# A change to a kernel

A Trainium2 kernel in Tile for eight cores. Each change is traced through the code before it is run; then its result is given, and at the end why.

## The inputs

From the reference program:

~~~python
D_MODEL = 2048
BATCH = 1
SEQ = 512
DEPTH = 1
CTX_LEN = 256
GRID_W = 64
D_MIX = D_MODEL
GLA_HEADS = 4
GLA_DK = 128
GLA_DV = 256
GLA_KW = GLA_HEADS * GLA_DK
GLA_VW = GLA_HEADS * GLA_DV
GATE_RANK = 16
GATE_NORM = 16.0
CHUNK = 64
CONV_W = D_MIX - GLA_VW
CONV_K = 3
FFN_HIDDEN = -(-8 * D_MODEL // (3 * 256)) * 256
IN_COLS = 2 * GLA_KW + 2 * GLA_VW + 2 * GATE_RANK + 3 * CONV_W
EPS = 1e-6
kernel_name = "hymba_style_gla_shortconv_flow_block"
_drawn_inputs = setup_float32
def setup_float32(seed: int = 0) -> dict:
    key = jax.random.key(0)
    ks = jax.random.split(key, 24)
    nrm = lambda k, shape, s: jax.random.normal(k, shape, jnp.float32) * s
    D, L = D_MODEL, DEPTH
    return {
        "x": nrm(ks[0], (BATCH, SEQ, D), 1.0),
        "c": nrm(ks[1], (BATCH, D), 1.0),
        "ctx": nrm(ks[2], (BATCH, CTX_LEN, D), 1.0),
        "c_ctx": nrm(ks[3], (D,), 1.0),
        "w_mod": nrm(ks[4], (L, D, 6 * D), 0.5 * D ** -0.5),
        "b_mod": nrm(ks[5], (L, 6 * D), 0.01),
        "norm1_g": 1.0 + nrm(ks[6], (L, D), 0.05),
        "norm2_g": 1.0 + nrm(ks[7], (L, D), 0.05),
        "w_in": nrm(ks[8], (L, D, IN_COLS), D ** -0.5),
        "w_gate_f": nrm(ks[9], (L, GATE_RANK, GLA_KW), GATE_RANK ** -0.5),
        "b_gate_f": nrm(ks[10], (L, GLA_KW), 0.1),
        "w_gate_b": nrm(ks[11], (L, GATE_RANK, GLA_KW), GATE_RANK ** -0.5),
        "b_gate_b": nrm(ks[12], (L, GLA_KW), 0.1),
        "gla_norm_g": 1.0 + nrm(ks[13], (L, GLA_DV), 0.05),
        "conv_w": nrm(ks[14], (L, CONV_K, CONV_W), CONV_K ** -0.5),
        "w_out": nrm(ks[15], (L, D_MIX, D), D_MIX ** -0.5),
        "w_ffn_gate": nrm(ks[16], (L, D, FFN_HIDDEN), D ** -0.5),
        "w_ffn_up": nrm(ks[17], (L, D, FFN_HIDDEN), D ** -0.5),
        "w_ffn_down": nrm(ks[18], (L, FFN_HIDDEN, D), FFN_HIDDEN ** -0.5),
        "final_g": 1.0 + nrm(ks[19], (D,), 0.05),
    }
def setup_float32(seed=0):
    import zlib
    import numpy as np
    out = dict(_drawn_inputs(seed))
    spreads = {}
    factors = {'ctx': 3.25,
     'c_ctx': 4.959,
     'b_mod': 3.826,
     'norm2_g': 3.762,
     'w_gate_f': 3.641,
     'b_gate_f': 8.0,
     'w_gate_b': 3.18,
     'b_gate_b': 8.0,
     'gla_norm_g': 7.403}
    for name, (base, spread) in spreads.items():
        noise = np.random.default_rng([zlib.crc32(name.encode()), seed]).standard_normal(out[name].shape)
        drawn = base * np.exp(spread * noise) if base else spread * noise
        out[name] = __import__('jax').numpy.asarray(drawn.astype(out[name].dtype))
    for name, factor in factors.items():
        out[name] = (out[name] * factor).astype(out[name].dtype)
    return out
def setup_inputs():
    return {k: jnp.asarray(v).astype(jnp.bfloat16) for k, v in setup_float32(0).items()}
~~~

## The kernel

This version passes the check below. Lines that stand in the diff are not repeated here, as marked.

~~~python
import concourse.bass as bass
from concourse import mybir
AX = ("core_a", "core_b", "hbm")
G = [list(range(8))]
ACT = mybir.ActivationFunctionType
ALU = mybir.AluOpType
BF = mybir.dt.bfloat16
F32 = mybir.dt.float32
D = 2048
EPS = 1e-6
def input_shard_spec():
    return {
        "norm1_g": (None, AX),
        "norm2_g": (None, AX),
        "w_gate_f": (None, None, ("core_a", "core_b")),
        "b_gate_f": (None, ("core_a", "core_b")),
        "w_gate_b": (None, None, ("core_a", "core_b")),
        "b_gate_b": (None, ("core_a", "core_b")),
        "gla_norm_g": (None, "hbm"),
        "conv_w": (None, None, AX),
        "w_out": (None, None, AX),
        "w_ffn_down": (None, None, AX),
        "final_g": (AX,),
    }
def kernel(tc, ins, outs):
    nc = tc.nc
    V, S, T, GP, SP = nc.vector, nc.scalar, nc.tensor, nc.gpsimd, nc.sync
    KB = 1024
    pid = SP.partition_id()
    pidg = GP.partition_id()
    from contextlib import ExitStack
    with ExitStack() as es:
        ar = es.enter_context(tc.sbuf_pool(name="arena", bufs=1))
        ps = es.enter_context(tc.psum_pool(name="psum", bufs=8))
        region = {"M": [172 * KB, 195 * KB], "E": [195 * KB, 208 * KB - 32], "L": [195 * KB, 208 * KB - 32],
                  "C": [24 * KB, 32 * KB + 512], "A": [122 * KB, 148 * KB], "Z": [97 * KB, 100 * KB]}
        placed = {}
        def at(off, shape, dt, name, bufs=None):
            return ar.tile(shape, dt, name=name, tag=name, offset=off, bufs=bufs)
        def sb(shape, dt, name, bufs=1, r="M"):
            if name not in placed:
                n = 1
                for v_ in shape[1:]:
                    n *= v_
                n *= 4 if dt == F32 else 2
                n = (n + 31) // 32 * 32 * bufs
                placed[name] = region[r][0]
                region[r][0] += n
                assert region[r][0] <= region[r][1], (name, r, region)
            return at(placed[name], shape, dt, name, bufs)
        def pt(shape, dt=F32, name="ps"):
            return ps.tile(shape, dt, name=name, tag="ps")
        x_d = ins["x"].rearrange("o (t p) d -> p (o t) d", p=128)
        ctx_d = ins["ctx"].rearrange("o (t p) d -> p (o t) d", p=128)
        wm_d = ins["w_mod"].rearrange("o (k p) (g c) -> p (o k) g c", p=128, g=6)
        wi_d = ins["w_in"].rearrange("o (k p) c -> p (o k) c", p=128)
        wo_d = ins["w_out"].rearrange("o (k p) c -> p (o k) c", p=128)
        wg_d = ins["w_ffn_gate"].rearrange("o (k p) c -> p (o k) c", p=128)
# ... lines 59 to 131 stand in the diff
        GP.affine_select(out=maskf[:], in_=maskf[:], compare_op=ALU.is_ge, fill=0.0, base=0,
                         pattern=[[1, 128]], channel_multiplier=-1)
        GP.memset(maskf[0:64, 64:128], 0.0)
        GP.memset(maskb[:], 1.0)
        GP.affine_select(out=maskb[:], in_=maskb[:], compare_op=ALU.is_ge, fill=0.0, base=0,
                         pattern=[[-1, 128]], channel_multiplier=1)
        GP.memset(maskb[64:128, 0:64], 0.0)
# ... lines 139 to 156 stand in the diff
        V.reciprocal(ce[:], ce[:])
        cs = sb([32, 128], BF, "cs", r="E")
        V.tensor_mul(cs[:], ce[:], crow[:])
        pc = pt([128, 32], BF)
        T.transpose(pc[:], cs[:], ident[0:32, 0:32])
        csT = sb([128, 2, 16], BF, "csT")
        V.tensor_copy(csT[:], pc[:].rearrange("p (w k) -> p w k", w=2))
        pv = pt([128, 22], BF)
        T.transpose(pv[:], vrow[:], ident[0:22, 0:22])
        vec = sb([128, 22], F32, "vec")
        V.tensor_copy(vec[:], pv[:])
        bsc1 = sb([128, 2], F32, "bsc1")
        V.tensor_scalar_add(bsc1[:], vec[:, 2:4], 1.0)
        bsc2 = sb([128, 2], F32, "bsc2")
        V.tensor_scalar_add(bsc2[:], vec[:, 8:10], 1.0)
        nbg = sb([128, 2], F32, "nbg")
        V.tensor_scalar_mul(nbg[:], vec[:, 16:18], -1.0)
        pm = [[pt([128, 2], name="pm") for i in range(2)] for g in range(2)]
        for k in range(16):
            for g in range(2):
                for i in range(2):
                    T.matmul(pm[g][i][:], lhsT=wA[:, k, g, i * 128 : i * 128 + 128], rhs=csT[:, :, k],
                             start=k == 0, stop=k == 15)
# ... lines 180 to 223 stand in the diff
            pl = pt([32, 128], BF)
            T.transpose(pl[:], lg[:], ident[:])
            V.tensor_copy(lT[:, t * 128 : t * 128 + 128], pl[:])
# ... lines 227 to 233 stand in the diff
        for d in range(2):
            base = (100 + 11 * d) * KB
            for nm, off, w in [("zc", 0, 768), ("L", 3, 768), ("cum", 6, 768), ("eq", 9, 512)]:
                gla[d][nm] = at(base + off * KB, [128, w], F32, f"{nm}{d}")
            gla[d]["nla"], gla[d]["dd"], gla[d]["ekd"] = gla[d]["L"], gla[d]["zc"], gla[d]["zc"]
            gla[d]["suf"] = gla[d]["L"]
            gla[d]["ek"] = gla[d]["cum"] if d == 0 else gla[d]["L"]
            gla[d]["dec"] = sb([128, 12], F32, f"dec{d}")
        def gates(seg):
            c0, n = SEG[seg]
            sl = slice(c0, c0 + n)
            ch = n // 64
            for d in range(2):
                g = gla[d]
                p = pt([128, n])
                T.matmul(p[:], lhsT=wgt[:, d, :], rhs=lT[:, sl], start=True, stop=True)
                V.tensor_scalar(g["zc"][:, sl], p[:], nbg[:, d : d + 1], 40.0, ALU.add, ALU.min)
                S.activation(g["zc"][:, sl], g["zc"][:, sl], ACT.Exp)
                S.activation(g["L"][:, sl], g["zc"][:, sl], ACT.Ln, bias=1.0)
                V.scalar_tensor_tensor(g["nla"][:, sl], p[:], nbg[:, d : d + 1], g["L"][:, sl], ALU.add, ALU.max)
                V.tensor_tensor_scan(g["cum"][:, sl], smask[:, 0:n], g["nla"][:, sl], 0.0, ALU.mult, ALU.add)
                cu = g["cum"][:, sl].rearrange("p (c t) -> p c t", t=64)
                dd = g["dd"][:, sl]
                ddc = dd.rearrange("p (c t) -> p c t", t=64)
                last = cu[:, :, 63:64]
                S.activation(g["dec"][:, c0 // 64 : c0 // 64 + ch], last.rearrange("p c o -> p (c o)"), ACT.Exp,
                             scale=-1.0 / 16)
                lastb = last.to_broadcast([128, ch, 64])
                if d == 0:
                    V.tensor_tensor(ddc, cu, lastb, ALU.subtract)
                    S.activation(g["ekd"][:, sl], dd, ACT.Exp, scale=1.0 / 16)
                    src = g["cum"]
                else:
                    GP.tensor_tensor(dd, g["cum"][:, sl], g["nla"][:, sl], ALU.subtract)
                    if seg == 0:
                        V.tensor_tensor(g["suf"][:, 0:512].rearrange("p (c t) -> p c t", t=64), lastb, ddc, ALU.subtract)
                    S.activation(g["ekd"][:, sl], dd, ACT.Exp, scale=-1.0 / 16)
                    src = g["suf"]
                if seg == 0:
                    S.activation(g["eq"][:], src[:, 0:512], ACT.Exp, scale=-1.0 / 16)
                    S.activation(g["ek"][:, 0:512], src[:, 0:512], ACT.Exp, scale=1.0 / 16)
        kT = sb([128, 768], BF, "kT", r="A")
        qT = sb([128, 512], BF, "qT", r="A")
        qe = [sb([128, 512], BF, f"qe{d}", r="A") for d in range(2)]
        ke = [sb([128, 512], BF, f"ke{d}", r="A") for d in range(2)]
        kd = [sb([128, 768], BF, f"kd{d}", r="A") for d in range(2)]
        kdt = [sb([128, 6, 128], BF, f"kdt{d}", r="A") for d in range(2)]
# ... lines 281 to 287 stand in the diff
            S.copy(kT[:, sl], p[:])
            for d in range(2):
# ... lines 290 to 295 stand in the diff
                    T.transpose(pk[:, t, :], kd[d][:, c0 + t * 128 : c0 + t * 128 + 128], ident[:])
                V.tensor_copy(kdt[d][:, c0 // 128 : c0 // 128 + nt, :], pk[:])
                for e in range(2):
                    dp = pt([128, nt, 128])
                    b = e * 64
                    for t in range(nt):
                        dsp[d][c0 // 64 + 2 * t + e] = dp[:, t, :]
                        T.matmul(dp[:, t, :], lhsT=kdt[d][b : b + 64, c0 // 128 + t, :],
                                 rhs=v_sb[b : b + 64, c0 // 128 + t, :], start=True, stop=True)
        state = [None, None]
        seqs = ([8, 9, 10, 11] + list(range(8)), [11, 10, 9, 8] + list(range(7, -1, -1)))
        def recur(steps):
            for n in steps:
                for d in range(2):
                    c = seqs[d][n]
                    st = state[d]
                    if n >= 4:
                        S.copy(sprev[d][:, c, :], st[:])
                    if n == 11:
                        continue
                    new = sb([128, 128], F32, f"st{d}", bufs=3, r="A")
                    if st is None:
                        V.tensor_copy(new[:], dsp[d][c])
# ... lines 319 to 342 stand in the diff
                T.matmul(psc[:, t, :], lhsT=ke[d][:, t * 128 : t * 128 + 128], rhs=qe[d][:, t * 128 : t * 128 + 128],
                         start=True, stop=True)
# ... lines 345 to 357 stand in the diff
            for t in range(4):
                T.matmul(po[:, t * 128 : t * 128 + 128], lhsT=v_sb[:, t, :], rhs=scm[d][:, t, :], start=first,
                         stop=False, skip_group_check=True)
                first = False
        for n in range(8):
            for d in range(2):
                c = n if d == 0 else 7 - n
                T.matmul(po[:, c * 64 : c * 64 + 64], lhsT=sprev[d][:, c, :], rhs=qe[d][:, c * 64 : c * 64 + 64],
# ... lines 366 to 390 stand in the diff
                         yv[:].rearrange("p r w -> p (r w)")[:, h * 256 : h * 256 + 256])
        mo = [at((156 + 4 * h) * KB, [128, 8, 256], BF, f"mo{h}") for h in range(2)]
        mc = [at((164 + 4 * h) * KB, [128, 8, 256], BF, f"mc{h}") for h in range(2)]
        oss8 = sb([8, 512], F32, "oss8")
        def bcast(cc, i, dst, src, pat="R p f -> S p R f"):
            n = cc.remote_dma_broadcast_einops(dst, src, remote_sem=cc.sems[i], repeat=pat)
            cc.wait_inc(cc.sems[i], n, acquire=[dst])
        sh2a = sb([128, 8, 2], F32, "sh2a")
        sh2o = sb([128, 2], F32, "sh2o")
        pr = pt([128, 6])
        for g in range(3):
            for i in range(2):
                for k in range(16):
                    T.matmul(pr[:, g * 2 + i : g * 2 + i + 1], lhsT=wm3[:, k, g, i * 128 : i * 128 + 128],
                             rhs=csT[:, 0, k : k + 1], start=k == 0, stop=k == 15)
        gt1 = sb([128, 2], F32, "gt1")
        V.tensor_add(gt1[:], pr[:, 0:2], vec[:, 4:6])
        V.tensor_add(sh2o[:], pr[:, 2:4], vec[:, 6:8])
        s2 = sb([128, 2], F32, "s2")
        V.tensor_add(s2[:], pr[:, 4:6], bsc2[:])
        V.tensor_mul(s2[:], s2[:], vec[:, 14:16])
        with tc.collective(replica_groups=G, shared_outs=[oss8[:], mo[0][:], mo[1][:], mc[0][:], mc[1][:], sh2a[:]],
                           sems=6) as cc:
            bcast(cc, 0, oss8[:], oss[:], "R p f -> S (R p) f")
            bcast(cc, 1, mo[0][:], og[0][:])
            bcast(cc, 2, mo[1][:], og[1][:])
# ... lines 417 to 442 stand in the diff
            for t in range(4):
                T.transpose(p[:, t * 128 : t * 128 + 128], xown[:, t, i * 128 : i * 128 + 128], ident[:])
            V.tensor_copy(xT[:, i, :], p[:])
        xn = [sb([128, 2, 256], F32, f"xn{h}") for h in range(2)]
        mm = [sb([128, 2, 256], BF, f"mm{h}") for h in range(2)]
        ssr = [sb([1, 256], F32, f"ssr{h}") for h in range(2)]
        ss8 = [sb([8, 256], F32, f"ss8{h}") for h in range(2)]
        mall = [at((68 + 8 * h) * KB, [128, 8, 2, 256], BF, f"mall{h}") for h in range(2)]
        h2 = [at((84 + 8 * h) * KB, [128, 16, 256], BF, f"h2{h}") for h in range(2)]
        h2t = [at((156 + 4 * h) * KB, [128, 16, 128], BF, f"h2t{h}") for h in range(2)]
        def outproj(h):
            hs = slice(h * 256, h * 256 + 256)
            for R in range(8):
                V.tensor_mul(mo[h][:, R, :], mo[h][:, R, :], rb[R // 2][:, hs])
            p1 = pt([1, 256])
# ... lines 458 to 466 stand in the diff
                S.activation(xsq[:], xn[h][:, i, :], ACT.Square)
                T.matmul(p1[:], lhsT=onesb[:, 0:1], rhs=xsq[:], start=i == 0, stop=i == 1)
            S.copy(ssr[h][:], p1[:])
        outproj(0)
        outproj(1)
        with tc.collective(replica_groups=G, shared_outs=[t[:] for t in ss8 + mall], sems=4) as cc:
            for h in range(2):
# ... lines 474 to 481 stand in the diff
        fgb = sb([128, 256], F32, "fgb")
        xtok = at(168 * KB, [128, 4, 256], F32, "xtok")
        def late_small():
            p = pt([128, 256])
            for k in range(16):
                T.matmul(p[:], lhsT=csB[:, k, :], rhs=wgt2[:, k, :], start=k == 0, stop=False)
            T.matmul(p[:], lhsT=onesb[0:1, :], rhs=rows[:, 0, :], start=False, stop=True)
            S.copy(gt2b[:], p[:])
            p = pt([128, 256])
            T.matmul(p[:], lhsT=onesb[0:1, :], rhs=rows[:, 1, :], start=True, stop=True)
            S.copy(fgb[:], p[:])
            for t in range(4):
                p = pt([128, 256])
                for i in range(2):
# ... lines 496 to 506 stand in the diff
                V.tensor_scalar_add(h2[h][:, k, :], h2[h][:, k, :], sh2a[:, R, i : i + 1])
            GP.tensor_copy(h2t[h][:], h2[h][:, :, bass.ds((pidg % 2) * 128, 128)])
        acto = [sb([128, 5, 256], BF, f"acto{h}", r="L") for h in range(2)]
        actt = [sb([128, 128], BF, f"actt{h}", r="L") for h in range(2)]
        acta = [at(22 * h * KB, [128, 8, 5, 256], BF, f"acta{h}") for h in range(2)]
        actx = [at((22 * h + 20) * KB, [128, 8, 128], BF, f"actx{h}") for h in range(2)]
        def glu(o, pg_, pu_, n):
            sg = sb([128, 256], BF, "sg", bufs=3, r="L")
            S.activation(sg[:, 0:n], pg_[:], ACT.Silu)
            V.tensor_mul(o, pu_[:], sg[:, 0:n])
        def ffn_up(h, js):
            pgs = {j: pt([128, 256]) for j in js}
            pus = {j: pt([128, 256]) for j in js}
            for k in range(16):
                for j in js:
                    T.matmul(pgs[j][:], lhsT=wgm[:, k, j * 128 : j * 128 + 128], rhs=h2[h][:, k, :], start=k == 0, stop=k == 15)
                    T.matmul(pus[j][:], lhsT=wum[:, k, j * 128 : j * 128 + 128], rhs=h2[h][:, k, :], start=k == 0, stop=k == 15)
            for j in js:
                glu(acto[h][:, j, :], pgs[j], pus[j], 256)
        def ffn_tail(h):
            pg_, pu_ = pt([128, 128]), pt([128, 128])
            for k in range(16):
# ... lines 529 to 535 stand in the diff
        ffn_up(0, [4])
        ffn_tail(0)
        late_small()
        ffn_up(1, [0])
        ffn_up(1, [1])
        ffn_up(1, [2])
        ffn_up(1, [3])
        ffn_up(1, [4])
        ffn_tail(1)
        with tc.collective(replica_groups=G, shared_outs=[t[:] for t in acta + actx], sems=6) as cc:
            for h in range(2):
                bcast(cc, 3 * h, acta[h][:, :, 0:3, :], acto[h][:, 0:3, :], "R p j f -> S p R j f")
                bcast(cc, 3 * h + 1, acta[h][:, :, 3:5, :], acto[h][:, 3:5, :], "R p j f -> S p R j f")
                bcast(cc, 3 * h + 2, actx[h][:], actt[h][:])
        pay = [sb([128, 129], F32, f"pay{t}", r="L") for t in range(4)]
        yall = [at((100 + 5 * t) * KB, [128, 8, 129], F32, f"yall{t}") for t in range(4)]
        def down(t):
            h, ts = t // 2, slice((t % 2) * 128, (t % 2) * 128 + 128)
            p = pt([128, 256])
            n = 0
            for js in ([0, 1, 2], [3, 4]):
                for R in range(8):
                    for j in js:
                        T.matmul(p[:], lhsT=acta[h][:, R, j, ts], rhs=wd[:, R * 5 + j, :], start=n == 0, stop=False)
                        n += 1
            av = actx[h][:].rearrange("p (j e) t -> p j (e t)", e=2)
            for j in range(4):
                T.matmul(p[:], lhsT=av[:, j, ts], rhs=wd[:, 40 + j, :], start=False, stop=j == 3)
            y = sb([128, 256], F32, "y", bufs=2, r="L")
            V.tensor_mul(y[:], p[:], gt2b[:])
            V.tensor_add(y[:], y[:], xtok[:, t, :])
            V.tensor_mul(pay[t][:, 0:128].bitcast(BF), y[:], fgb[:])
            yj = sb([128, 256], BF, "yj", bufs=2, r="L")
            S.activation(yj[:], y[:], ACT.Square, accum_out=pay[t][:, 128:129])
        for t in range(4):
            down(t)
        with tc.collective(replica_groups=G, shared_outs=[t[:] for t in yall], sems=4) as cc:
            for t in range(4):
                bcast(cc, t, yall[t][:], pay[t][:])
        for t in range(4):
            r = sb([128, 1], F32, "rf", bufs=2)
            ssv = yall[t][:, :, 128:129].rearrange("p r o -> p (r o)")
            V.reduce_sum(r[:], ssv, axis=mybir.AxisListType.X)
            S.activation(r[:], r[:], ACT.Ln, scale=1.0 / D, bias=epsc[:])
            S.activation(r[:], r[:], ACT.Exp, scale=-0.5)
            ot = at((120 + 4 * t) * KB, [128, 8, 256], BF, f"ot{t}")
            V.tensor_scalar_mul(ot[:], yall[t][:].bitcast(BF)[:, :, 0:256], r[:])
            SP.dma_start(out=out_d[:, t, :], in_=ot[:].rearrange("p r c -> p (r c)"))
~~~

## The check

Each version is built for the chip and then run in the instruction-level simulator with its race detector on. The run must end, and the outputs must be finite and agree with the reference within bounds. A version can fail by a data race, a semaphore race, a deadlock, NaN or inf, wrong values, a read of memory that it has not written, or a refusal by the build. The simulator fills memory that was never written with NaN and refuses most reads of bytes that still belong to an earlier tile. Tile gives a tile its slot at its first write; tiles of one tag take their slots in the order in which the code first writes them, while other ready work may be reordered; a deadlock over slots is found when the kernel is built.

## Change 1, to the kernel above

~~~diff
--- before.py
+++ after.py
@@ -59,73 +59,58 @@
         wu_d = ins["w_ffn_up"].rearrange("o (k p) c -> p (o k) c", p=128)
         wd_d = ins["w_ffn_down"].rearrange("o (k p) c -> p (o k) c", p=128)
         out_d = outs[0].rearrange("o (t p) d -> p (o t) d", p=128)
+        hist = []
+        def ld(out, in_, after=None):
+            i = SP.dma_start(out=out, in_=in_)
+            if len(hist) >= 4:
+                tc.add_manual_dep(i.ins, hist[-4].ins.name, mybir.DependencyInfo(
+                    mybir.DependencyClass.Sync, mybir.DependencyReason.DATA), reason="window of loads")
+            if after is not None:
+                tc.add_manual_dep(i.ins, after.ins.name, mybir.DependencyInfo(
+                    mybir.DependencyClass.Sync, mybir.DependencyReason.DATA), reason="exchange first")
+            hist.append(i)
+            return i
+        S.preload_act_table_set("natural_log_exp_and_others")
+        wA = at(24 * KB, [128, 16, 2, 256], BF, "wA")
+        xr = at(40 * KB, [96, D], BF, "xr")
+        def load_wA(k0, k1):
+            for k in range(k0, k1, 4):
+                for g in range(2):
+                    SP.dma_start(out=wA[:, k : k + 4, g, :], in_=wm_d[:, k : k + 4, g, bass.ds(pid * 256, 256)])
+        SP.dma_start(out=xr[0:64, :], in_=ins["x"].rearrange("o t d -> (o t) d")[bass.ds(pid * 64, 64), :])
+        SP.dma_start(out=xr[64:96, :], in_=ins["ctx"].rearrange("o t d -> (o t) d")[bass.ds(pid * 32, 32), :])
+        load_wA(0, 8)
         crow = sb([32, 128], BF, "crow")
         SP.dma_start(out=crow[0:16, :], in_=ins["c"].rearrange("o (k q) -> (o k) q", q=128))
         SP.dma_start(out=crow[16:32, :], in_=ins["c_ctx"].rearrange("(k q) -> k q", q=128))
         vrow = sb([22, 128], BF, "vrow")
-        S.dma_start(out=vrow[12:14, :], in_=ins["norm1_g"].rearrange("o (i q) -> (o i) q", q=128))
-        S.dma_start(out=vrow[14:16, :], in_=ins["norm2_g"].rearrange("o (i q) -> (o i) q", q=128))
-        S.dma_start(out=vrow[16:17, :], in_=ins["b_gate_f"][:, :])
-        S.dma_start(out=vrow[17:18, :], in_=ins["b_gate_b"][:, :])
-        S.dma_start(out=vrow[18:19, :], in_=ins["gla_norm_g"][:, :])
-        S.dma_start(out=vrow[19:22, :], in_=ins["conv_w"].rearrange("o j c -> (o j) c"))
-        wgt = sb([32, 2, 128], BF, "wgt")
-        V.memset(wgt[:], 0.0)
-        S.dma_start(out=wgt[0:16, 0, :], in_=ins["w_gate_f"].rearrange("o r c -> (o r) c"))
-        S.dma_start(out=wgt[16:32, 1, :], in_=ins["w_gate_b"].rearrange("o r c -> (o r) c"))
-        SP.dma_start(
-            out=vrow[0:12, :].rearrange("(g i) q -> g i q", g=6) if False else vrow[0:12, :],
-            in_=ins["b_mod"].rearrange("o (g r i q) -> (o g) r i q", g=6, r=8, i=2)[:, bass.ds(pid, 1)].rearrange(
-                "g r i q -> (g r i) q"
-            )
-            if False
-            else ins["b_mod"].rearrange("o (g c) -> (o g) c", g=6)[:, bass.ds(pid * 256, 256)],
-        )
-        wA = at(24 * KB, [128, 16, 2, 256], BF, "wA")
-        for k in range(0, 16, 4):
-            for g in range(2):
-                SP.dma_start(out=wA[:, k : k + 4, g, :], in_=wm_d[:, k : k + 4, g, bass.ds(pid * 256, 256)])
-        xr = [at(i * 4 * KB, [128, D], BF, f"xr{i}") for i in range(6)]
+        SP.dma_start(out=vrow[0:12, :], in_=ins["b_mod"].rearrange("o (g c) -> (o g) c", g=6)[:, bass.ds(pid * 256, 256)])
+        load_wA(8, 16)
         w_in = {}
         wvg = at(68 * KB, [128, 16, 160], BF, "wvg")
+        hcol = (pid // 2) * 128
         def load_in(name, off, col):
             w_in[name] = at(off, [128, 16, 128], BF, "w_" + name)
-            for k in range(0, 16, 8):
-                SP.dma_start(out=w_in[name][:, k : k + 8, :], in_=wi_d[:, k : k + 8, bass.ds(col, 128)])
-        for t in range(2):
-            SP.dma_start(out=xr[t][:], in_=x_d[:, t, :])
-        SP.dma_start(out=wvg[:, :, 128:160], in_=wi_d[:, :, 3072:3104])
-        for k in range(0, 16, 8):
-            SP.dma_start(out=wvg[:, k : k + 8, 0:128], in_=wi_d[:, k : k + 8, bass.ds(pid * 128 + 1024, 128)])
-        for t in range(2, 4):
-            SP.dma_start(out=xr[t][:], in_=x_d[:, t, :])
-        hcol = (pid // 2) * 128
-        load_in("k", 73 * KB, hcol + 512)
-        for t in range(2):
-            SP.dma_start(out=xr[4 + t][:], in_=ctx_d[:, t, :])
-        load_in("q", 77 * KB, hcol)
-        load_in("g", 81 * KB, pid * 128 + 2048)
-        load_in("cc", 85 * KB, pid * 128 + 4128)
-        load_in("cx", 89 * KB, pid * 128 + 5152)
-        load_in("cb", 93 * KB, pid * 128 + 3104)
-        xown = sb([128, 4, 256], BF, "xown", r="E")
-        SP.dma_start(out=xown[:], in_=x_d[:, :, bass.ds(pid * 256, 256)])
-        rows = sb([1, 2, 256], BF, "rows")
-        SP.dma_start(out=rows[:, 0, :], in_=ins["b_mod"][:, bass.ds(pid * 256 + 5 * D, 256)])
-        SP.dma_start(out=rows[:, 1, :], in_=ins["final_g"].rearrange("(o c) -> o c", o=1))
-        wm3 = at(0, [128, 16, 3, 256], BF, "wm3")
-        for g in range(3):
-            for k in range(0, 16, 8):
-                SP.dma_start(out=wm3[:, k : k + 8, g, :], in_=wm_d[:, k : k + 8, 2 + g, bass.ds(pid * 256, 256)])
-        wout = at(148 * KB, [128, 16, 256], BF, "wout")
-        for k in range(0, 16, 8):
-            SP.dma_start(out=wout[:, k : k + 8, :], in_=wo_d[:, k : k + 8, :])
+            for k in range(0, 16, 4):
+                ld(w_in[name][:, k : k + 4, :], wi_d[:, k : k + 4, bass.ds(col, 128)])
         ident = sb([128, 128], BF, "ident")
         identf = sb([128, 128], F32, "identf")
         GP.memset(identf[:], 0.0)
         GP.affine_select(out=identf[:], in_=identf[:], compare_op=ALU.not_equal, fill=1.0, base=0,
                          pattern=[[-1, 128]], channel_multiplier=1)
         GP.tensor_copy(ident[:], identf[:])
+        epsc = sb([128, 1], F32, "epsc")
+        GP.memset(epsc[:], EPS)
+        GP.dma_start(out=vrow[12:14, :], in_=ins["norm1_g"].rearrange("o (i q) -> (o i) q", q=128))
+        GP.dma_start(out=vrow[14:16, :], in_=ins["norm2_g"].rearrange("o (i q) -> (o i) q", q=128))
+        GP.dma_start(out=vrow[16:17, :], in_=ins["b_gate_f"][:, :])
+        GP.dma_start(out=vrow[17:18, :], in_=ins["b_gate_b"][:, :])
+        GP.dma_start(out=vrow[18:19, :], in_=ins["gla_norm_g"][:, :])
+        GP.dma_start(out=vrow[19:22, :], in_=ins["conv_w"].rearrange("o j c -> (o j) c"))
+        wgt = sb([32, 2, 128], BF, "wgt")
+        V.memset(wgt[:], 0.0)
+        GP.dma_start(out=wgt[0:16, 0, :], in_=ins["w_gate_f"].rearrange("o r c -> (o r) c"))
+        GP.dma_start(out=wgt[16:32, 1, :], in_=ins["w_gate_b"].rearrange("o r c -> (o r) c"))
         maskf = sb([128, 128], F32, "maskf", r="E")
         maskb = sb([128, 128], F32, "maskb", r="E")
         GP.memset(maskf[:], 1.0)
@@ -139,18 +124,42 @@
         smask = sb([128, 512], F32, "smask", r="E")
         GP.memset(smask[:], 1.0)
         GP.memset(smask[:].rearrange("p (c t) -> p c t", t=64)[:, :, 0:1], 0.0)
-        epsc = sb([128, 1], F32, "epsc")
-        GP.memset(epsc[:], EPS)
         onesb = sb([128, 128], BF, "onesb")
         GP.memset(onesb[:], 1.0)
         ones8 = sb([8, 128], F32, "ones8")
         GP.memset(ones8[:], 1.0)
-        selh = sb([8, 4, 128], F32, "selh", r="E")
-        GP.memset(selh[:], 1.0)
-        GP.affine_select(out=selh[:], in_=selh[:], compare_op=ALU.is_ge, fill=0.0, base=0,
-                         pattern=[[-2, 4], [0, 128]], channel_multiplier=1)
-        GP.affine_select(out=selh[:], in_=selh[:], compare_op=ALU.is_ge, fill=0.0, base=1,
-                         pattern=[[2, 4], [0, 128]], channel_multiplier=-1)
+        sel4 = sb([8, 4], F32, "sel4")
+        GP.memset(sel4[:], 1.0)
+        GP.affine_select(out=sel4[:], in_=sel4[:], compare_op=ALU.is_ge, fill=0.0, base=0,
+                         pattern=[[-2, 4]], channel_multiplier=1)
+        GP.affine_select(out=sel4[:], in_=sel4[:], compare_op=ALU.is_ge, fill=0.0, base=1,
+                         pattern=[[2, 4]], channel_multiplier=-1)
+        bsel = sb([4, 4, 128], BF, "bsel", r="E")
+        GP.memset(bsel[:], 1.0)
+        GP.affine_select(out=bsel[:], in_=bsel[:], compare_op=ALU.is_equal, fill=0.0, base=0,
+                         pattern=[[-1, 4], [0, 128]], channel_multiplier=1)
+        hx = at(148 * KB, [128, 8, 16, 64], BF, "hx")
+        hc = at(164 * KB, [128, 8, 16, 32], BF, "hc")
+        ss = sb([96, 2], F32, "ss")
+        junk = at(100 * KB, [96, D], BF, "junk")
+        S.activation(junk[:], xr[:], ACT.Square, accum_out=ss[:, 0:1])
+        S.activation(ss[:, 0:1], ss[:, 0:1], ACT.Ln, scale=1.0 / D, bias=epsc[0:96, :])
+        S.activation(ss[:, 0:1], ss[:, 0:1], ACT.Exp, scale=-0.5)
+        diag = at(107 * KB, [96, 96], BF, "diag")
+        V.tensor_scalar_mul(diag[:], identf[0:96, 0:96], ss[:, 0:1])
+        hm = at(104 * KB, [128, 16, 64], BF, "hm")
+        hmc = at(106 * KB, [128, 16, 32], BF, "hmc")
+        phx = [pt([128, 8, 64]) for _ in range(2)]
+        phc = pt([128, 16, 32])
+        for k in range(16):
+            T.matmul(phx[k // 8][:, k % 8, :], lhsT=xr[0:64, k * 128 : k * 128 + 128], rhs=diag[0:64, 0:64],
+                     start=True, stop=True)
+        V.tensor_copy(hm[:, 0:8, :], phx[0][:])
+        S.copy(hm[:, 8:16, :], phx[1][:])
+        for k in range(16):
+            T.matmul(phc[:, k, :], lhsT=xr[64:96, k * 128 : k * 128 + 128], rhs=diag[64:96, 64:96],
+                     start=True, stop=True)
+        V.tensor_copy(hmc[:], phc[:])
         ce = sb([32, 128], F32, "ce", r="E")
         S.activation(ce[:], crow[:], ACT.Exp, scale=-1.0)
         V.tensor_scalar_add(ce[:], ce[:], 1.0)
@@ -180,44 +189,64 @@
         ab = sb([128, 2, 2, 2], F32, "ab")
         for i in range(2):
             V.tensor_scalar(ab[:, i, 0, :], pm[1][i][:], bsc1[:, i : i + 1], vec[:, 12 + i : 13 + i], ALU.add, ALU.mult)
-            V.tensor_scalar(ab[:, i, 1, :], pm[0][i][:], vec[:, i : i + 1], None, ALU.add)
-        aball = sb([128, 8, 8], F32, "aball")
-        with tc.collective(replica_groups=G, shared_outs=[aball[:]], sems=1) as cc:
-            n = cc.remote_dma_broadcast_einops(aball[:], ab[:].rearrange("p i k w -> p (i k w)"),
-                                               remote_sem=cc.sems[0], repeat="R p f -> S p R f")
-            cc.wait_inc(cc.sems[0], n, acquire=[aball[:]])
+            abl = V.tensor_scalar(ab[:, i, 1, :], pm[0][i][:], vec[:, i : i + 1], None, ALU.add)
+        aball = sb([128, 8, 2, 2, 2], F32, "aball")
+        ld(wvg[:, :, 128:160], wi_d[:, :, 3072:3104])
+        for k in range(0, 16, 4):
+            ld(wvg[:, k : k + 4, 0:128], wi_d[:, k : k + 4, bass.ds(pid * 128 + 1024, 128)], after=abl if k == 8 else None)
+        load_in("k", 73 * KB, hcol + 512)
+        load_in("q", 77 * KB, hcol)
+        load_in("g", 81 * KB, pid * 128 + 2048)
+        load_in("cc", 85 * KB, pid * 128 + 4128)
+        load_in("cx", 89 * KB, pid * 128 + 5152)
+        load_in("cb", 93 * KB, pid * 128 + 3104)
+        xown = sb([128, 4, 256], BF, "xown", r="E")
+        ld(xown[:], x_d[:, :, bass.ds(pid * 256, 256)])
+        rows = sb([1, 2, 256], BF, "rows")
+        ld(rows[:, 0, :], ins["b_mod"][:, bass.ds(pid * 256 + 5 * D, 256)])
+        ld(rows[:, 1, :], ins["final_g"].rearrange("(o c) -> o c", o=1))
+        wm3 = at(0, [128, 16, 3, 256], BF, "wm3")
+        wout = at(148 * KB, [128, 16, 256], BF, "wout")
+        for g in range(3):
+            for k in range(0, 16, 4):
+                ld(wm3[:, k : k + 4, g, :], wm_d[:, k : k + 4, 2 + g, bass.ds(pid * 256, 256)])
+        for k in range(0, 16, 4):
+            ld(wout[:, k : k + 4, :], wo_d[:, k : k + 4, :])
+        with tc.collective(replica_groups=G, shared_outs=[hx[:], hc[:], aball[:]], sems=4) as cc:
+            for half in range(2):
+                hsl = slice(half * 8, half * 8 + 8)
+                n = cc.remote_dma_broadcast_einops(hx[:, :, hsl, :], hm[:, hsl, :], remote_sem=cc.sems[half],
+                                                   repeat="R p k t -> S p R k t")
+                cc.wait_inc(cc.sems[half], n, acquire=[hx[:, :, hsl, :]])
+            n = cc.remote_dma_broadcast_einops(aball[:].rearrange("p r i k w -> p r (i k w)"),
+                                               ab[:].rearrange("p i k w -> p (i k w)"),
+                                               remote_sem=cc.sems[2], repeat="R p f -> S p R f")
+            cc.wait_inc(cc.sems[2], n, acquire=[aball[:]])
+            n = cc.remote_dma_broadcast_einops(hc[:], hmc[:], remote_sem=cc.sems[3], repeat="R p k t -> S p R k t")
+            cc.wait_inc(cc.sems[3], n, acquire=[hc[:]])
         hT = at(44 * KB, [128, 16, 768], BF, "hT")
-        junk = at(40 * KB, [128, D], BF, "junk")
-        rs = sb([128, 6], F32, "rs")
-        diag = {}
-        def stats(t):
-            ss = sb([128, 1], F32, "ss", bufs=3)
-            S.activation(junk[:], xr[t][:], ACT.Square, accum_out=ss[:])
-            S.activation(ss[:], ss[:], ACT.Ln, scale=1.0 / D, bias=epsc[:])
-            S.activation(ss[:], ss[:], ACT.Exp, scale=-0.5)
-            diag[t] = sb([128, 128], BF, f"diag{t}", r="A")
-            V.tensor_scalar_mul(diag[t][:], identf[:], ss[:])
-        def make_h(t0, w):
-            for t in (t0, t0 + 1):
-                stats(t)
+        for w, (src, c0, n) in enumerate(((hx, 0, 512), (hc, 512, 256))):
             for k in range(16):
                 R, i = divmod(k, 2)
-                p = pt([128, 256])
-                for j in range(2):
-                    T.matmul(p[:, j * 128 : j * 128 + 128], lhsT=xr[t0 + j][:, k * 128 : k * 128 + 128],
-                             rhs=diag[t0 + j][:], start=True, stop=True)
-                a, b = aball[:, R, i * 4 + w : i * 4 + w + 1], aball[:, R, i * 4 + 2 + w : i * 4 + 3 + w]
-                o = hT[:, k, t0 * 128 : t0 * 128 + 256]
-                if k % 3 == 2:
-                    S.activation(o, p[:], ACT.Identity, scale=a, bias=b)
+                o = hT[:, k, c0 : c0 + n].rearrange("p (r t) -> p r t", r=8)
+                a_, b_ = aball[:, R, i, 0, w : w + 1], aball[:, R, i, 1, w : w + 1]
+                if k % 4 == 3:
+                    S.activation(o, src[:, :, k, :], ACT.Identity, scale=a_, bias=b_)
                 else:
-                    V.tensor_scalar(o, p[:], a, b, ALU.mult, ALU.add)
+                    V.tensor_scalar(o, src[:, :, k, :], a_, b_, ALU.mult, ALU.add)
+        pw = pt([128, 512])
+        for i in range(10):
+            T.matmul(pw[:], lhsT=ident[:], rhs=hm[:, 0:8, :], start=True, stop=True)
+        def hrhs(c0, n, k):
+            return hT[:, k, c0 : c0 + n]
+        def hstat(t, k):
+            return hT[:, k, t * 128 : t * 128 + 128]
         v_sb = sb([128, 6, 128], BF, "v_sb", r="A")
         lT = sb([32, 768], BF, "lT", r="A")
         def proj_vg(t):
             p = pt([128, 160])
             for k in range(16):
-                T.matmul(p[:], lhsT=hT[:, k, t * 128 : t * 128 + 128], rhs=wvg[:, k, :], start=k == 0, stop=k == 15)
+                T.matmul(p[:], lhsT=hstat(t, k), rhs=wvg[:, k, :], start=k == 0, stop=k == 15)
             S.copy(v_sb[:, t, :], p[:, 0:128])
             lg = sb([128, 32], BF, "lg", bufs=2)
             V.tensor_scalar_mul(lg[:], p[:, 128:160], -1.0)
@@ -227,7 +256,7 @@
         def proj(name, c0, n):
             p = pt([128, n])
             for k in range(16):
-                T.matmul(p[:], lhsT=w_in[name][:, k, :], rhs=hT[:, k, c0 : c0 + n], start=k == 0, stop=k == 15)
+                T.matmul(p[:], lhsT=w_in[name][:, k, :], rhs=hrhs(c0, n, k), start=k == 0, stop=k == 15)
             return p
         SEG = [(0, 512), (512, 256)]
         gla = [dict() for _ in range(2)]
@@ -281,7 +310,7 @@
         sprev = [sb([128, 8, 128], BF, f"sprev{d}", r="A") for d in range(2)]
         scm = [sb([128, 4, 128], BF, f"scm{d}", r="A") for d in range(2)]
         dsp = [[None] * 12 for _ in range(2)]
-        def k_parts(seg):
+        def k_proj(seg):
             c0, n = SEG[seg]
             sl = slice(c0, c0 + n)
             p = proj("k", c0, n)
@@ -290,6 +319,9 @@
                 GP.tensor_mul(kd[d][:, sl], kT[:, sl], gla[d]["ekd"][:, sl])
                 if seg == 0:
                     V.tensor_mul(ke[d][:], kT[:, sl], gla[d]["ek"][:, 0:512])
+        def k_states(seg):
+            c0, n = SEG[seg]
+            for d in range(2):
                 nt = n // 128
                 pk = pt([128, nt, 128], BF)
                 for t in range(nt):
@@ -319,24 +351,24 @@
                     else:
                         V.scalar_tensor_tensor(new[:], st[:], gla[d]["dec"][:, c : c + 1], dsp[d][c], ALU.mult, ALU.add)
                     state[d] = new
-        make_h(0, 0)
-        for t in (0, 1):
-            proj_vg(t)
-        make_h(2, 0)
-        for t in (2, 3):
+        for t in range(4):
             proj_vg(t)
         gates(0)
-        make_h(4, 1)
+        k_proj(0)
         for t in (4, 5):
             proj_vg(t)
         gates(1)
-        k_parts(1)
-        recur(range(0, 4))
-        k_parts(0)
+        k_proj(1)
         pq = proj("q", 0, 512)
         S.mul(qT[:], pq[:], 128 ** -0.5)
         for d in range(2):
             V.tensor_mul(qe[d][:], qT[:], gla[d]["eq"][:])
+        k_states(1)
+        recur(range(0, 4))
+        pg = proj("g", 0, 512)
+        gs = sb([128, 512], F32, "gs", r="C")
+        S.activation(gs[:], pg[:], ACT.Silu)
+        k_states(0)
         for d in range(2):
             psc = pt([128, 4, 128])
             for t in range(4):
@@ -345,13 +377,17 @@
             m = (maskf, maskb)[d]
             V.tensor_tensor(scm[d][:], psc[:], m[:].unsqueeze(1).to_broadcast([128, 4, 128]), ALU.mult)
         recur(range(4, 12))
-        pg = proj("g", 0, 512)
-        ge = sb([128, 512], F32, "ge", r="C")
-        gs = sb([128, 512], F32, "gs", r="C")
-        S.activation(ge[:], pg[:], ACT.Exp, scale=-1.0)
-        V.tensor_scalar_add(ge[:], ge[:], 1.0)
-        V.reciprocal(ge[:], ge[:])
-        V.scalar_tensor_tensor(gs[:], pg[:], vec[:, 18:19], ge[:], ALU.mult, ALU.mult)
+        pcc = proj("cc", 0, 512)
+        ccs = sb([128, 512], F32, "ge", r="C")
+        S.copy(ccs[:], pcc[:])
+        pcx = proj("cx", 0, 512)
+        up = sb([128, 8, 66], F32, "up", r="C")
+        GP.memset(up[:], 0.0)
+        V.tensor_mul(up[:, :, 1:65], pcx[:].rearrange("p (r w) -> p r w", w=64), ccs[:].rearrange("p (r w) -> p r w", w=64))
+        yv = sb([128, 8, 64], F32, "yv", r="C")
+        S.mul(yv[:], up[:, :, 1:65], vec[:, 20:21])
+        V.scalar_tensor_tensor(yv[:], up[:, :, 0:64], vec[:, 19:20], yv[:], ALU.mult, ALU.add)
+        V.scalar_tensor_tensor(yv[:], up[:, :, 2:66], vec[:, 21:22], yv[:], ALU.mult, ALU.add)
         po = pt([128, 512])
         first = True
         for d in range(2):
@@ -366,25 +402,15 @@
                          start=False, stop=n == 7 and d == 1, skip_group_check=True)
         osq = sb([128, 512], BF, "osq", r="E")
         S.activation(osq[:], po[:], ACT.Square)
+        og = [sb([128, 256], BF, f"og{h}", r="E") for h in range(2)]
+        for h in range(2):
+            V.scalar_tensor_tensor(og[h][:], po[:, h * 256 : h * 256 + 256], vec[:, 18:19],
+                                   gs[:, h * 256 : h * 256 + 256], ALU.mult, ALU.mult)
+        pcb = proj("cb", 0, 512)
         pss = pt([1, 512])
         T.matmul(pss[:], lhsT=onesb[:, 0:1], rhs=osq[:], start=True, stop=True)
         oss = sb([1, 512], F32, "oss", r="E")
         S.copy(oss[:], pss[:])
-        og = [sb([128, 256], BF, f"og{h}", r="E") for h in range(2)]
-        for h in range(2):
-            V.tensor_mul(og[h][:], po[:, h * 256 : h * 256 + 256], gs[:, h * 256 : h * 256 + 256])
-        pcc = proj("cc", 0, 512)
-        ccs = sb([128, 512], F32, "ge", r="C")
-        S.copy(ccs[:], pcc[:])
-        pcx = proj("cx", 0, 512)
-        up = sb([128, 8, 66], F32, "up", r="C")
-        GP.memset(up[:], 0.0)
-        V.tensor_mul(up[:, :, 1:65], pcx[:].rearrange("p (r w) -> p r w", w=64), ccs[:].rearrange("p (r w) -> p r w", w=64))
-        yv = sb([128, 8, 64], F32, "yv", r="C")
-        S.mul(yv[:], up[:, :, 1:65], vec[:, 20:21])
-        V.scalar_tensor_tensor(yv[:], up[:, :, 0:64], vec[:, 19:20], yv[:], ALU.mult, ALU.add)
-        V.scalar_tensor_tensor(yv[:], up[:, :, 2:66], vec[:, 21:22], yv[:], ALU.mult, ALU.add)
-        pcb = proj("cb", 0, 512)
         yc = [sb([128, 256], BF, f"yc{h}", r="E") for h in range(2)]
         for h in range(2):
             V.tensor_mul(yc[h][:], pcb[:, h * 256 : h * 256 + 256],
@@ -417,26 +443,31 @@
             bcast(cc, 3, mc[0][:], yc[0][:])
             bcast(cc, 4, mc[1][:], yc[1][:])
             bcast(cc, 5, sh2a[:], sh2o[:])
+        p4 = pt([4, 512])
+        T.matmul(p4[:], lhsT=sel4[:], rhs=oss8[:], start=True, stop=True)
+        r4f = sb([4, 512], F32, "r4f", r="Z")
+        r4 = sb([4, 512], BF, "r4", r="Z")
+        S.activation(r4f[:], p4[:], ACT.Ln, scale=1.0 / 256, bias=epsc[0:4, :])
+        S.activation(r4[:], r4f[:], ACT.Exp, scale=-0.5)
         rb = []
         for h4 in range(4):
             p = pt([128, 512])
-            T.matmul(p[:], lhsT=selh[:, h4, :], rhs=oss8[:], start=True, stop=True)
-            r = at((33 + 2 * h4) * KB, [128, 512], F32, f"rb{h4}")
-            S.activation(r[:], p[:], ACT.Ln, scale=1.0 / 256, bias=epsc[:])
-            S.activation(r[:], r[:], ACT.Exp, scale=-0.5)
-            rb.append(r)
+            T.matmul(p[:], lhsT=bsel[:, h4, :], rhs=r4[:], start=True, stop=True)
+            rb.append(p)
         wgm = at(100 * KB, [128, 16, 640], BF, "wgm")
         wum = at(120 * KB, [128, 16, 640], BF, "wum")
         wgx = at(140 * KB, [128, 16, 128], BF, "wgx")
         wux = at(144 * KB, [128, 16, 128], BF, "wux")
-        for k in range(0, 16, 4):
-            SP.dma_start(out=wgm[:, k : k + 4, :], in_=wg_d[:, k : k + 4, bass.ds(pid * 640, 640)])
-            SP.dma_start(out=wum[:, k : k + 4, :], in_=wu_d[:, k : k + 4, bass.ds(pid * 640, 640)])
+        for c0, c1 in ((0, 384), (384, 640)):
+            for k in range(0, 16, 4):
+                ld(wgm[:, k : k + 4, c0:c1], wg_d[:, k : k + 4, bass.ds(pid * 640 + c0, c1 - c0)])
+                ld(wum[:, k : k + 4, c0:c1], wu_d[:, k : k + 4, bass.ds(pid * 640 + c0, c1 - c0)])
         for k in range(0, 16, 8):
-            SP.dma_start(out=wgx[:, k : k + 8, :], in_=wg_d[:, k : k + 8, bass.ds(hcol + 5120, 128)])
-            SP.dma_start(out=wux[:, k : k + 8, :], in_=wu_d[:, k : k + 8, bass.ds(hcol + 5120, 128)])
+            ld(wgx[:, k : k + 8, :], wg_d[:, k : k + 8, bass.ds(hcol + 5120, 128)])
+            ld(wux[:, k : k + 8, :], wu_d[:, k : k + 8, bass.ds(hcol + 5120, 128)])
         wgt2 = at(24 * KB, [128, 16, 256], BF, "wgt2")
-        SP.dma_start(out=wgt2[:], in_=wm_d[:, :, 5, bass.ds(pid * 256, 256)])
+        for k in range(0, 16, 8):
+            ld(wgt2[:, k : k + 8, :], wm_d[:, k : k + 8, 5, bass.ds(pid * 256, 256)])
         xT = at(66 * KB, [128, 2, 512], BF, "xT")
         for i in range(2):
             p = pt([128, 512], BF)
@@ -458,9 +489,9 @@
             for i in range(2):
                 p = pt([128, 256])
                 for R in range(8):
-                    T.matmul(p[:], lhsT=wout[:, 8 + R, i * 128 : i * 128 + 128], rhs=mc[h][:, R, :], start=R == 0, stop=False)
+                    T.matmul(p[:], lhsT=wout[:, R, i * 128 : i * 128 + 128], rhs=mo[h][:, R, :], start=R == 0, stop=False)
                 for R in range(8):
-                    T.matmul(p[:], lhsT=wout[:, R, i * 128 : i * 128 + 128], rhs=mo[h][:, R, :], start=False, stop=R == 7)
+                    T.matmul(p[:], lhsT=wout[:, 8 + R, i * 128 : i * 128 + 128], rhs=mc[h][:, R, :], start=False, stop=R == 7)
                 V.scalar_tensor_tensor(xn[h][:, i, :], p[:], gt1[:, i : i + 1], xT[:, i, hs], ALU.mult, ALU.add)
                 S.mul(mm[h][:, i, :], xn[h][:, i, :], s2[:, i : i + 1])
                 xsq = sb([128, 256], BF, "xsq", bufs=2)
@@ -474,8 +505,8 @@
                 bcast(cc, 2 * h, ss8[h][:], ssr[h][:], "R p f -> S (R p) f")
                 bcast(cc, 2 * h + 1, mall[h][:], mm[h][:], "R p i f -> S p R i f")
         wd = at(44 * KB, [128, 44, 256], BF, "wd")
-        for k in range(0, 44, 11):
-            SP.dma_start(out=wd[:, k : k + 11, :], in_=wd_d[:, k : k + 11, :])
+        for k in range(0, 44, 4):
+            ld(wd[:, k : k + 4, :], wd_d[:, k : k + 4, :])
         csB = at(164 * KB, [128, 16, 128], BF, "csB")
         V.tensor_copy(csB[:], csT[:, 0, :].unsqueeze(2).to_broadcast([128, 16, 128]))
         gt2b = sb([128, 256], F32, "gt2b")
@@ -496,11 +527,12 @@
                     T.transpose(p[:, i * 128 : i * 128 + 128], xn[t // 2][:, i, (t % 2) * 128 : (t % 2) * 128 + 128], identf[:])
                 S.copy(xtok[:, t, :], p[:])
         r2 = [sb([128, 256], F32, f"r2{h}") for h in range(2)]
-        def make_h2(h):
+        def make_r2(h):
             p = pt([128, 256])
             T.matmul(p[:], lhsT=ones8[:], rhs=ss8[h][:], start=True, stop=True)
             S.activation(r2[h][:], p[:], ACT.Ln, scale=1.0 / D, bias=epsc[:])
             S.activation(r2[h][:], r2[h][:], ACT.Exp, scale=-0.5)
+        def make_h2(h):
             for k in range(16):
                 R, i = divmod(k, 2)
                 V.tensor_mul(h2[h][:, k, :], mall[h][:, R, i, :], r2[h][:])
@@ -529,7 +561,9 @@
                 T.matmul(pg_[:], lhsT=wgx[:, k, :], rhs=h2t[h][:, k, :], start=k == 0, stop=k == 15)
                 T.matmul(pu_[:], lhsT=wux[:, k, :], rhs=h2t[h][:, k, :], start=k == 0, stop=k == 15)
             glu(actt[h][:], pg_, pu_, 128)
+        make_r2(0)
         make_h2(0)
+        make_r2(1)
         ffn_up(0, [0, 1, 2])
         make_h2(1)
         ffn_up(0, [3])
~~~

### Trace

1. Hunks, in order.
 - Loads: `ld` adds a window of four. `xr` becomes one [96, D] tile at 40 KB. Small loads move from ACT to the GpSimd queue.
 - Constants: `sel4` and `bsel` replace `selh`. New tiles are `hx` (148 KB), `hc` (164 KB), `junk`, `hm`, `hmc`, `diag`, and PSUM `phx`, `phc`.
 - Exchange: one collective carries `hx`, `hc`, `aball` on 4 semaphores. `wm3` and `wout` loads are written just before it.
 - `hT` is made from `hx`/`hc`; `pw` is a matmul filler.
 - `k_parts` splits into `k_proj` and `k_states`. The projections `g`, `cc`, `cx` move, and SiLU replaces the exp chain.
 - `rb` becomes four PSUM tiles fed by `r4`.
 - Weight loads are re-cut, the `outproj` order swaps, and `make_r2` splits off.

2. Normalization. `xr` rows 0–63 hold tokens pid·64 onward and rows 64–95 hold 32 context tokens. `junk` takes 4096 bytes at 100–104 KB, `hm` 2048 bytes at 104 KB, `hmc` 1024 at 106 KB, `diag` 192 at 107 KB. `epsc` is written before the Ln that reads `epsc[0:96, :]`. `ss[:, 1]` is never written and never read. For k=0 the product is `xr[0:64, 0:128]`ᵀ times `diag[0:64, 0:64]` into `phx[0][:, 0, :]`; k=8 goes to `phx[1][:, 0, :]`; k=15 to `phx[1][:, 7, :]`. Each `phx` is 8·64·4 = 2048 bytes, one bank. The context matmuls start both operands at partition 64.

3. Does `start=True` on every slice of one bank lose data? The Trainium skill's PSUM page says `first_mm` clears written-bits over the bank, not data. Each slice is one complete matmul with no later accumulation, so nothing is lost.

4. Exchange indices. `hx[:, R, k, t]` is token R·64+t, feature k·128+p. The write to `hT[:, k, 0:512]` viewed `(r t)` with r=8 puts it in column R·64+t; for `hc`, 256/8 = 32 matches. `aball[:, R, i, 0, w]` with `R, i = divmod(k, 2)`: k=0 gives (0,0), k=7 gives (3,1), k=15 gives (7,1). `ab[:, i, 0, :]` is the scale and `ab[:, i, 1, :]` the shift, used as `ALU.mult, ALU.add`. The four sends use `cc.sems[0]` to `cc.sems[3]`, each with its own `wait_inc`. No semaphore is shared.

5. Bytes at 148 KB. `hx` is 8·16·64·2 = 16384 bytes, 148–164 KB; `wout` is 8192 bytes, 148–156 KB. The `ld(wout...)` lines stand before the collective that first writes `hx`, although the `hx` tile call stands earlier. Since a slot is taken at the first write, can `wout` take the bytes first? If it did, `wout` would be held until `outproj`, which needs `hT`, which needs `hx`: a cycle.

6. When can the first `wout` load go? Loads count: index 0 is the gate slice, 1–4 the `wvg` quarters, 5–28 the six `load_in` weights, 29 `xown`, 30–31 `rows`, 32–43 `wm3`, 44–47 `wout`. Index 3 waits for `abl`. Index 44 waits on 40, then 36, 32, ... down to 0; index 47 goes 43, ..., 7, 3. So index 44's own chain does not contain index 3.

7. Correction to the comfort of the `abl` edge: residues 0, 1 and 2 of the window are not gated by it. Chain 44→40→…→0 is still eleven completed loads deep, each paying roughly 2 µs of completion by the skill's DMA page. `hx` needs the first two SP loads, one Square, small VectorE work and 16 short matmuls. The SP queue also issues the `xr` and `wA` loads before index 0. A scheduler that follows modelled readiness therefore reaches the `hx` write well before index 44. One that ranked the SP loads purely by written order would not. Nothing printed forces the second reading, since other ready work may be reordered and the edges are `Sync`. This remains possible, not shown.

8. Other overlaps. `wm3` fills 0–24 KB, now free. `wA` ends at 40 KB where `xr` begins, and `hT` is 44–68 KB. Region C: `gs`, `ge`, `up`, `yv` sum to 2048+2048+2112+2048 = 8256, under 8704. `r4f` and `r4` take 3072 bytes of Z, exactly its size; their last reader precedes the `h2[1]` writes in code order. `mo` at 156 KB and `mc` at 164 KB follow the reads of `hx` and `hc`.

9. Regions. E: 512+256+512+512+2048+1024+2048+1024+2048+1024+1024 = 12032 bytes, against 13280. M: up to `dec` 4480, `oss8` 6528, the small sets 6688, `xn` 10784, `mm` 12832, `ssr` 14880, `ss8` 16928, `xsq` 17952, `gt2b`, `fgb` 20000, `r2` 22048, `rf` 22112, under 23552. A loses the six `diag` tiles.

10. Gates and `k_proj`. `k_proj(0)` reads `ekd` and `ek` columns 0–511 after `gates(0)`. `gates(1)` touches columns 512–767 of the same tiles. Chunks 8–11 for `recur(range(0, 4))` come from `k_states(1)`, written just before it.

11. PSUM slots. `k_states(1)` holds 4 `dp` tiles, freed by `recur(0..3)`, which needs no later bank. Next in order come `pg`, `pk`, two `dp`, `pk`, two `dp`, two `psc`; `pg` is freed by SiLU, each `pk` by its copy. Four `dp` and two `psc` make six live. Later four `rb` stay until both `outproj` calls, plus `p1` and one `p`: six of eight. The early run `phx`, `phx`, `phc`, `pc`, `pv`, four `pm` is nine, but the first three are freed by copies that need nothing later. No cycle.

12. New operands. `sel4[p, j]` is 1 for p in {2j, 2j+1}, so `p4[j]` sums a head's two cores. `bsel[p, j, :]` is 1 for p=j, so `rb[j]` is row j of `r4` on all partitions. `V.tensor_mul(mo, mo, rb)` has one PSUM input. `scalar_tensor_tensor` for `og` reads PSUM `po` and SBUF `gs`. GpSimd touches only SBUF. `gs` no longer contains `vec[:, 18:19]`, which `og` now multiplies in.

13. `pw`: output [128, 512], moving operand `hm[:, 0:8, :]` of 8·64 = 512 elements. Both count 512 and `hm` is written. The result is never read. A builder that insisted on equal ranks would refuse; the skill does not say so.

14. Load re-cuts. `wgm` columns 0–383 and 384–639 cover 640. `wd` in steps of 4 covers 0–43 in 11 trips. `outproj` starts on `mo` with `start=R == 0` and stops on `mc` with `R == 7`. `make_r2(1)` comes before `make_h2(1)`.

15. Weighing. Data flow, indices, banks and space close. The riskiest access is the `hx` write over bytes `wout` also claims; the line that closes it is the window edge on `hist[-4]`, which leaves `wout` eleven loads deep. If the order came out the other way, the build would find a deadlock over slots. A pass is the likelier forecast.

Verdict before the run: it passes the check (chance of passing: 69 in 100).

### Result

The version deadlocked.

~~~text
concourse.bass_interp.DeadlockException: Deadlock detected!
Tile hx_164 (needed by I-366, InstRemoteDMABroadcastHostgenTriggerAnt from kernel.py::215) is waiting for a slot of tag 'hx' (without tag= or offset=, a tile's tag is its name) of pool 'arena' (bufs=1); live tiles on the bytes of that tag's free slots: wout_348.
If tiles on the same bytes must be live at the same time, give one of them other bytes, for example with offset= or a larger ring window.
Core 0, ins I-368, InstRemoteDMABroadcastHostgenTriggerAnt from kernel.py::218 deadlocked waiting for instruction I-366, InstRemoteDMABroadcastHostgenTriggerAnt from kernel.py::215 to complete in instruction I-368
Core 0, ins I-369, InstRemoteWaitInc from kernel.py::220 deadlocked waiting for instruction I-366, InstRemoteDMABroadcastHostgenTriggerAnt from kernel.py::215 to complete in instruction I-369
Core 0, ins I-369, InstRemoteWaitInc from kernel.py::220 deadlocked waiting for instruction I-368, InstRemoteDMABroadcastHostgenTriggerAnt from kernel.py::218 to complete in instruction I-369
Core 0, ins I-370, InstRemoteDMABroadcastHostgenTriggerAnt from kernel.py::218 deadlocked waiting for instruction I-366, InstRemoteDMABroadcastHostgenTriggerAnt from kernel.py::215 to complete in instruction I-370
Core 0, ins I-370, InstRemoteDMABroadcastHostgenTriggerAnt from kernel.py::218 deadlocked waiting for instruction I-369, InstRemoteWaitInc from kernel.py::220 to start in instruction I-370
Core 0, ins I-371, InstRemoteWaitInc from kernel.py::220 deadlocked waiting for instruction I-366, InstRemoteDMABroadcastHostgenTriggerAnt from kernel.py::215 to complete in instruction I-371
Core 0, ins I-371, InstRemoteWaitInc from kernel.py::220 deadlocked waiting for instruction I-370, InstRemoteDMABroadcastHostgenTriggerAnt from kernel.py::218 to complete in instruction I-371
[cut]
~~~

## Trying a fix

Step 5 found this cycle. The message's hx_164 is the tile at 148–164 KB; its first write, broadcast I-366, waits while wout_348 holds 148–156 KB. The first writes of overlapping tiles keep program order, so here the wout loads go behind the reads of hx; timing cannot help.

~~~diff
--- before.py
+++ after.py
@@ -211,6 +211,4 @@
             for k in range(0, 16, 4):
                 ld(wm3[:, k : k + 4, g, :], wm_d[:, k : k + 4, 2 + g, bass.ds(pid * 256, 256)])
-        for k in range(0, 16, 4):
-            ld(wout[:, k : k + 4, :], wo_d[:, k : k + 4, :])
         with tc.collective(replica_groups=G, shared_outs=[hx[:], hc[:], aball[:]], sems=4) as cc:
             for half in range(2):
@@ -235,4 +233,6 @@
                 else:
                     V.tensor_scalar(o, src[:, :, k, :], a_, b_, ALU.mult, ALU.add)
+        for k in range(0, 16, 4):
+            ld(wout[:, k : k + 4, :], wo_d[:, k : k + 4, :])
         pw = pt([128, 512])
         for i in range(10):
~~~

The first write of wout now follows every read of hx in program order, and those reads need nothing from wout. The load window still points back to wm3, and later SP loads wait behind wout without feeding hx. The other placed tiles keep a usable order, and PSUM peaks stay within eight banks. The remaining risk is a race or a value fault in the moved projections or the new exchange, which the deadlock hid. Chance of passing: 85 in 100.

The patched version passed the check.

The run confirms that the four `wout` loads, once written behind the reads of `hx`, no longer form the cycle, and it shows no second fault. The patch cures the fault; the patched version was not run on a chip. While `hx` and `wout` share bytes, the `wout` loads cannot run beside the exchange of `hx` in any order. Giving one of the two tiles other bytes, as the message suggests, was not tried, and no other hunk was tested alone.

## Why change 1 failed

Tiles placed by offset on shared bytes keep their first writes in program order, and each waits for the last use of the tiles written earlier there; the `at` call reserves nothing. The rule is settled from the tools' source. `wout` is last used in `outproj`, which needs `hT` and so `hx`. Before the change no tile named `hx` stood at 148 KB, so the early `wout` load was harmless there.

On a chip. The build stops while the instructions are being ordered, so no program exists and nothing reaches a chip.

The trace in hindsight. Step 5 found the cycle, and step 7 argued it away: "A scheduler that follows modelled readiness therefore reaches the `hx` write well before index 44." Completion times from the DMA page were used to settle a question of order at build time. The freedom to reorder other ready work does not reach the first writes of tiles that share bytes, so neither readiness nor the load window could put `hx` first.

Step 6's index count is right, but it counts edges between loads, and those do not decide which tile claims the bytes. Step 8 is right that `mo` at 156 KB follows the reads of `hx` in code order; the same test applied to `wout` gives the deadlock. Step 15 named the window edge as the closing line, which it is not. The patched version keeps the window and changes the place of the four `wout` loads.

To carry over. When a change puts a new tile on bytes that another tile also claims, compare the first writes in code order, not the `at` calls. If the tile written first can be released only after work that needs the other, the build deadlocks, however late its loads would become ready.
